# A change to a kernel

A Trainium2 kernel in raw Bass. Each change is traced through the code before it is run; then its result is given, and at the end why.

## The inputs

From the reference program:

~~~python
D_MODEL = 1024
BATCH = 1
SEQ = 512
DEPTH = 2
DEC_BATCH = 8
DEC_SEQ = 1
PAST_LEN = 2048
PAGE_SIZE = 128
N_EVEN = (DEPTH + 1) // 2
N_ODD = DEPTH // 2
D_FF = ((8 * D_MODEL // 3 + 127) // 128) * 128
RMS_EPS = 1e-6
ROPE_THETA = 10000.0
CHUNK = 128
Q_BLOCK = 128
RET_HEADS = 4
RET_DK = D_MODEL // 8
RET_DV = D_MODEL // 4
SSM_HEADS = 16
SSM_HEAD_DIM = 64
SSM_D_INNER = SSM_HEADS * SSM_HEAD_DIM
SSM_STATE = 64
SSM_GROUPS = 2
CONV_W = 4
CONV_DIM = SSM_D_INNER + 2 * SSM_GROUPS * SSM_STATE
HYB_IN = 2 * RET_HEADS * RET_DK + 2 * RET_HEADS * RET_DV + SSM_D_INNER + CONV_DIM + SSM_HEADS
HYB_MIX = RET_HEADS * RET_DV + SSM_D_INNER
MLA_HEADS = 16
Q_LORA = 512
KV_LORA = 256
QK_NOPE = 64
QK_ROPE = 32
V_DIM = 64
MLA_IN = Q_LORA + KV_LORA + QK_ROPE
MLA_SCALE = (QK_NOPE + QK_ROPE) ** -0.5
kernel_name = 'hybrid_retention_ssd_mla_macaron_step'
~~~

The reference program's inputs, by name, type and shape:

~~~text
x_prompt: float32 [1, 512, 1024]
x_sample: float32 [8, 1, 1024]
state_ret: float32 [1, 8, 4, 128, 256]
state_ssm: float32 [1, 8, 16, 64, 64]
state_conv: float32 [1, 8, 3, 1280]
cache_ckv: float32 [1, 160, 128, 256]
cache_krope: float32 [1, 160, 128, 32]
page_table: int32 [8, 16]
norm_ffn1: float32 [2, 1024]
ffn1_w_in: float32 [2, 1024, 5632]
ffn1_w_out: float32 [2, 2816, 1024]
norm_mix: float32 [2, 1024]
norm_ffn2: float32 [2, 1024]
ffn2_w_in: float32 [2, 1024, 5632]
ffn2_w_out: float32 [2, 2816, 1024]
hyb_w_in: float32 [1, 1024, 5392]
hyb_w_out: float32 [1, 2048, 1024]
hyb_conv_w: float32 [1, 4, 1280]
hyb_conv_b: float32 [1, 1280]
hyb_dt_bias: float32 [1, 16]
hyb_a_log: float32 [1, 16]
hyb_d_skip: float32 [1, 16]
hyb_norm_w: float32 [1, 1024]
mla_w_in: float32 [1, 1024, 800]
mla_q_norm_w: float32 [1, 512]
mla_kv_norm_w: float32 [1, 256]
mla_w_uq: float32 [1, 512, 1536]
mla_w_uk: float32 [1, 256, 16, 64]
mla_w_uv: float32 [1, 256, 16, 64]
mla_w_o: float32 [1, 1024, 1024]
final_norm_w: float32 [1024]
~~~

## The kernel

This version passes the check below. Parts that the changes do not touch are left out, as marked.

~~~python
import numpy as np
import concourse.bass as bass
from concourse import mybir
from contextlib import ExitStack
F32 = mybir.dt.float32
F32R = mybir.dt.float32r
I32 = mybir.dt.int32
ALU = mybir.AluOpType
ACT = mybir.ActivationFunctionType
AX = mybir.AxisListType
P = 128
D = 1024
KD = D // P
NP_ = 512
NS = 8
T = NP_ + NS
TH = T // 2
TQ = T // 4
NTT = NP_ // P
FF = 2816
KF = FF // P
# ... lines 22 to 25 left out
RH, RDK, RDV = 4, 128, 256
SH, SHD = 16, 64
CONV_W = 4
XBC = 10
MH, NOPE, ROPE, VD = 16, 64, 32, 64
QL, KVL = 512, 256
MLA_SCALE = (NOPE + ROPE) ** -0.5
NEG = -1e30
R = 4
CW = 4 * P
# ... lines 36 to 41 stand in the diff
V_COLS = 180
NORM_COL = [V_FFN1[0], V_MIX[0], V_FFN2[0], V_FFN1[1], V_MIX[1], V_FFN2[1], V_FINAL]
class Shared:
    pass
class Plan:
    def __init__(self):
        self.n, self.turns = 0, [0, 0]
        self.set_of, self.turn_of = {}, {}
        self.first, self.count = {}, {}
        self.chunks = []
        self.order = []
    def step(self, name, chunks=0, unused=0):
        s = self.n % 2
        self.set_of[name], self.turn_of[name] = s, self.turns[s]
        self.turns[s] += 1
        self.n += 1
        self.first[name], self.count[name] = len(self.chunks), chunks + unused
        for c in range(chunks):
            self.chunks.append((name, c == chunks - 1, True))
        for c in range(unused):
            self.chunks.append((name, False, False))
        self.order.append(name)
# ... lines 64 to 73 stand in the diff
        if ph in FFNS:
            ffn_steps(plan, ph)
        elif ph == "hyb":
            hyb_steps(plan)
        else:
            mla_steps(plan)
    plan.step("final stats")
    while len(plan.chunks) % R:
        plan.chunks.append(("pad", False, False))
    for _ in range(R):
        plan.chunks.append(("pad", False, False))
    return plan
STORES = {"hyb": 4, "mla": 2}
FFNS = ("a0", "b0", "a1", "b1")
PHASES = ("a0", "hyb", "b0", "a1", "mla", "b1")
# ... lines 89 to 96 left out
    for g, after in enumerate(("ssm xT0", "ssm xT1", "ssm prep")):
# ... lines 98 to 165 left out
def program(nc, io, phases=PHASES):
    plan = make_plan(phases)
# ... lines 168 to 170 left out
    def at(name, shape, offset, dtype=F32):
        return nc.alloc_sbuf_tensor_at(name, shape, dtype, offset=offset)
    def sb(name, shape, dtype=F32):
# ... lines 174 to 176 left out
    XT, _ = sb("residual", [P, KD, T])
    XHR, XH_OFF = sb("x_high", [P, KD, ROW], F32R)
    XLR, XL_OFF = sb("x_low", [P, KD, ROW], F32R)
    XH, XL = XHR[:, :, 0:T], XLR[:, :, 0:T]
    WRAW, _ = sb("w_raw", [P, R, CW])
    WH, WH_OFF = sb("w_high", [P, R, CW], F32R)
    WL, _ = sb("w_low", [P, R, CW], F32R)
    RSTD, RSTD_OFF = sb("rstd", [P, T])
    SQS, SQS_OFF = sb("square_sums", [P, T])
    cursor[0] += 4 * T
    SQT, SQT_OFF = sb("squares", [P, 2, T])
    VT, VT_OFF = sb("variance", [P, 4, TQ])
    GU, GU_OFF = sb("gate_up", [P, 2, 2, T])
    SGT, SG_OFF = sb("silu_gate", [P, 2, T])
    HT, HT_OFF = sb("hidden", [P, 2, T])
    PV, _ = sb("vectors", [P, V_COLS])
    CON, _ = sb("constants", [P, 5, P])
    REGION = cursor[0]
# ... lines 195 to 202 stand in the diff
    sem = lambda name: stack.enter_context(nc.semaphore(name))
    w_loaded = [sem(f"w_loaded{i}") for i in range(R)]
    w_high = sem("w_high_done")
    w_split = sem("w_split_done")
    w_used = sem("w_used")
    acc_full = [sem(f"acc_full{i}") for i in range(2)]
    acc_free = [sem(f"acc_free{i}") for i in range(2)]
# ... lines 210 to 214 left out
    xh_done, xl_done = sem("x_high_done"), sem("x_low_done")
    stats_full, spread_full = sem("norm_sums_full"), sem("rstd_spread")
    rcp_done, root_done, rstd_done = sem("rcp_done"), sem("root_done"), sem("rstd_done")
    silu_done, hid_done = sem("silu_done"), sem("hidden_done")
    hh_done, hl_done = sem("hidden_high_done"), sem("hidden_low_done")
    dve_seq, act_seq, pool_seq = sem("dve_seq"), sem("act_seq"), sem("pool_seq")
# ... lines 221 to 226 stand in the diff
        return PS[:, bank0(step):bank0(step) + banks, 0:TH]
    def halves(ap):
        return ap.rearrange("p (b t) -> p b t", b=2)
    def wait_full(eng, step, i=None):
        n = plan.turn_of[step] + 1
        eng.wait_ge(acc_full[plan.set_of[step]], n if i is None else n + i)
    def wait_free(eng, step, i=None):
        n = plan.turn_of[step] + 1
        eng.wait_ge(acc_free[plan.set_of[step]], n if i is None else n + i)
    def acquire(pe, step, i=None):
        n = plan.turn_of[step]
        if n:
            pe.wait_ge(acc_free[plan.set_of[step]], n if i is None else n + i)
    nn_of = {}
    for n, ph in enumerate(phases):
        nn_of[ph] = n
    NN = len(phases)
    norm_col = [NORM_COL[PHASES.index(ph)] for ph in phases] + [V_FINAL]
    ffn_index = {f: n for n, f in enumerate(ph for ph in phases if ph in FFNS)}
    def wait_stored(eng, f):
        n = nn_of[f]
        if n and phases[n - 1] in STORES:
            eng.wait_ge(out_stored, 16 * sum(STORES[ph] for ph in phases[:n] if ph in STORES))
    def slot_free(eng, n, i=None, used=0, split=0):
        if n < R:
            return
        step, last, real = plan.chunks[n - R]
        if not real:
            eng.wait_ge(w_split, n - R + 1 if i is None else split * i + (n - R + 1))
        elif last:
            wait_full(eng, step, i)
        else:
            k = plan.used_through(n - R)
            eng.wait_ge(w_used, k if i is None else used * i + k)
    def split_high(act, n, i=None, used=0, split=0, per_slot=0):
        slot = n % R
        k = 16 * (n // R + 1)
        act.wait_ge(w_loaded[slot], k if i is None else 16 * per_slot * i + k)
        slot_free(act, n, i, used, split)
        nc.scalar.activation(WH[:, slot, :], WRAW[:, slot, :], ACT.Copy).then_inc(w_high, 1)
    def split_low(dve, n, i=None, per=0):
        slot = n % R
        dve.wait_ge(w_high, n + 1 if i is None else per * i + (n + 1))
        nc.vector.tensor_tensor(WL[:, slot, :], WRAW[:, slot, :], WH[:, slot, :].bitcast(F32),
                                ALU.subtract).then_inc(w_split, 1)
    def gemm(pe, step, mtiles, ktiles, rhs, i=None, split=0, before_k=None, cols=TH):
        acquire(pe, step, i)
        first, b0 = plan.first[step], bank0(step)
        blocks = [(k, m) for k in range(ktiles) for m in range(mtiles)]
        for c in range((len(blocks) + 3) // 4):
            n = first + c
            slot = n % R
            for j, (k, m) in enumerate(blocks[4 * c:4 * c + 4]):
                if before_k and m == 0:
                    before_k(k)
                if j == 0:
                    pe.wait_ge(w_split, n + 1 if i is None else split * i + (n + 1))
                wh, wl = (w[:, slot, j * P:(j + 1) * P] for w in (WH, WL))
                xh, xl = rhs(k)
                for w, x, start, stop in ((wh, xh, k == 0, False), (wh, xl, False, False),
                                          (wl, xh, False, k == ktiles - 1)):
                    for half in range(2):
                        mm = nc.tensor.matmul(PS[:, b0 + 2 * m + half, 0:cols], w,
                                              x[:, half * cols:(half + 1) * cols], start=start, stop=stop)
            if 4 * c + 4 >= len(blocks):
# ... lines 292 to 297 stand in the diff
        terms = [SQS[:]]
        if nn == 0:
            terms = [SQ0[:, t, :] for t in range(KD)]
            pe.wait_ge(c_loaded, 16)
        if nn == NN:
            terms += [SQT[:, 0, :], SQT[:, 1, :]]
        b0 = bank0(step)
        for n, term in enumerate(terms):
            if nn == 0:
                pe.wait_ge(squares_done, n // 2 + 1)
            elif n:
                pe.wait_ge(squares_done, 4 * nn + 3 + n)
            else:
                pe.wait_ge(squares_added, 4 * nn - (1 if nn == NN else 0))
# ... lines 312 to 315 left out
    def pe_spread(pe, step, nn):
        pe.wait_ge(root_done, nn + 1)
        b0 = bank0(step)
# ... lines 319 to 324 left out
    def first_wait(pe, nn):
        return lambda k: pe.wait_ge(xl_done, KD * nn + k + 1)
    e = Shared()
    e.AFTER, e.GU, e.GU_OFF, e.IDENT, e.NEGM, e.ONES = AFTER, GU, GU_OFF, IDENT, NEGM, ONES
    e.PS, e.PV, e.REGION, e.RSTD, e.SQS_OFF, e.RSTD_OFF = PS, PV, REGION, RSTD, SQS_OFF, RSTD_OFF
    e.SQT_OFF, e.UPTO, e.VT_OFF, e.WH, e.WH_OFF, e.WL = SQT_OFF, UPTO, VT_OFF, WH, WH_OFF, WL
    e.XH, e.XH_OFF, e.XL, e.acc, e.acc_free = XH, XH_OFF, XL, acc, acc_free
    e.acc_full, e.acquire, e.at, e.bank0, e.first_wait = acc_full, acquire, at, bank0, first_wait
    e.gemm, e.halves, e.io, e.nc, e.nn_of = gemm, halves, io, nc, nn_of
    e.out_stored, e.pe_stats, e.phases, e.plan, e.sem = out_stored, pe_stats, phases, plan, sem
    e.w_split, e.w_used, e.wait_free, e.wait_full, e.x_rhs = w_split, w_used, wait_free, wait_full, x_rhs
# ... lines 336 to 338 left out
    block = stack.enter_context(nc.Block())
    @block.sync
    def _(sp):
        def chunk(n):
            if n >= R:
                sp.wait_ge(w_split, n + 1 - R)
            sp.dma_start(WRAW[:, n % R, :], io["weights"][n]).then_inc(w_loaded[n % R], 16)
        def weight_chunks(n0, n1):
# ... lines 347 to 350 left out
            if n1 // R - n0 // R > 1:
                with sp.Fori(n0 // R, n1 // R) as i:
                    for s in range(R):
                        sp.wait_ge(w_split, R * i + (s + 1 - R))
                        sp.dma_start(WRAW[:, s, :], io["weights"][bass.ds(R * i + s, 1)]
                                     .rearrange("a p n -> (a p) n")).then_inc(w_loaded[s], 16)
# ... lines 357 to 359 left out
        sp.dma_start(XT[:, 0, :], io["x"][:, 0, :]).then_inc(x_first, 16)
        chunk(0)
        sp.dma_start(XT[:, 1, :], io["x"][:, 1, :]).then_inc(x_loaded[0], 16)
        for pair in range(1, 4):
            tiles = slice(2 * pair, 2 * pair + 2)
            sp.dma_start(XT[:, tiles, :], io["x"][:, tiles, :]).then_inc(x_loaded[pair], 16)
# ... lines 366 to 370 left out
        for t in range(KD):
            sp.wait_ge(y_done, t + 1)
            sp.dma_start(io["y"][:, t, :], XT[:, t, :]).then_inc(y_stored, 16)
        for s in range(R):
            sp.wait_ge(w_loaded[s], 16 * (NCH // R))
        sp.wait_ge(y_stored, 16 * KD)
    @block.tensor
    def _(pe):
        def ffn(f):
            nn = nn_of[f]
# ... lines 381 to 396 stand in the diff
            nc.tensor.matmul(PS[:, b, 0:256], WARM[:, 0:P], WARM[:], start=True, stop=True)
        for ph in phases:
            if ph in FFNS:
                ffn(ph)
            elif ph == "hyb":
                hy.pe(pe)
            else:
                ml.pe(pe)
        acquire(pe, "final stats")
        pe_stats(pe, "final stats", NN)
        pe_spread(pe, "final stats", NN)
    @block.scalar
    def _(act):
        ahead = [0]
        def splits(k):
            for _ in range(k):
                split_high(act, ahead[0])
                ahead[0] += 1
        def squares(nn, pair):
            if nn == 0:
                nc.scalar.activation(SQ0[:, 2 * pair:2 * pair + 2, :], XT[:, 2 * pair:2 * pair + 2, :],
                                     ACT.Square).then_inc(squares_done, 1)
                return
            q = 4 * nn + pair - 4
            if q:
                act.wait_ge(squares_added, q)
            if nn and pair == 0:
                act.wait_ge(rstd_done, nn)
            if nn == NN and pair == 3:
                for m in range(2):
                    act.wait_ge(last_done, m + 1)
                    nc.scalar.activation(SQT[:, m, :], XT[:, 6 + m, :], ACT.Square).then_inc(squares_done, 1)
            else:
                nc.scalar.activation(SQT[:], XT[:, 2 * pair:2 * pair + 2, :], ACT.Square).then_inc(squares_done, 1)
        def highs(nn, pair, tiles=range(2)):
            for m in tiles:
                t = 2 * pair + m
                nc.scalar.activation(XH[:, t, :], XT[:, t, :], ACT.Copy,
                                     scale=PV[:, norm_col[nn] + t:norm_col[nn] + t + 1]).then_inc(xh_done, 1)
        def roots(nn):
            act.wait_ge(rcp_done, nn + 1)
            nc.scalar.activation(VT[:, 2, :], VT[:, 1, :], ACT.Sqrt).then_inc(root_done, 1)
        def stats(step, nn):
            roots(nn)
            act.wait_ge(spread_full, nn + 1)
            b0 = bank0(step)
# ... lines 443 to 493 stand in the diff
        act.wait_ge(v_loaded, 16)
        act.wait_ge(x_first, 16)
        highs(0, 0, range(1))
        splits(1)
        act.wait_ge(x_loaded[0], 16)
        highs(0, 0, range(1, 2))
        for pair in range(1, 4):
            act.wait_ge(x_loaded[pair], 16)
            highs(0, pair)
            splits(1)
        for pair in range(4):
            squares(0, pair)
        env = Shared()
        env.splits, env.squares, env.highs, env.stats = splits, squares, highs, stats
# ... lines 508 to 516 left out
    def _(dve):
        ahead = [0]
        seq = [0]
        def splits(k):
            for _ in range(k):
                split_low(dve, ahead[0])
                ahead[0] += 1
# ... lines 524 to 527 left out
        def lows(nn, pair, tiles=range(2)):
            for m in tiles:
                t = 2 * pair + m
                dve.wait_ge(xh_done, KD * nn + t + 1)
                nc.vector.scalar_tensor_tensor(XL[:, t, :], XT[:, t, :],
                                               PV[:, norm_col[nn] + t:norm_col[nn] + t + 1],
                                               XH[:, t, :].bitcast(F32), ALU.mult,
                                               ALU.subtract).then_inc(xl_done, 1)
        def stats(step, nn):
# ... lines 537 to 539 left out
            if nn == NN:
# ... lines 541 to 543 left out
        def rstd4():
            return halves(RSTD[:]).unsqueeze(1).broadcast_to([P, 2, 2, TH])
        def gate_up(f, g, i=None):
            step = (f, "in", g)
            wait_full(dve, step, i)
            out = GU[:, g % 2].rearrange("p m (b t) -> p (m b) t", b=2)
            for m in range(2):
# ... lines 551 to 570 stand in the diff
                for m in range(2):
                    x = halves(XT[:, 2 * pair + m, :])
                    ins = nc.vector.scalar_tensor_tensor(x, acc(step)[:, 2 * m:2 * m + 2, :], scale, x, ALU.mult, ALU.add)
                    ins.then_inc(acc_free[plan.set_of[step]] if m else last_done, 1)
                wait_free(dve, step)
                dve.sem_inc(last_done, 1)
                return
            x = XT[:, 2 * pair:2 * pair + 2, :].rearrange("p m (b t) -> p (m b) t", b=2)
            nc.vector.scalar_tensor_tensor(x, acc(step), scale, x, ALU.mult,
# ... lines 580 to 617 stand in the diff
        dve.wait_ge(x_first, 16)
        lows(0, 0, range(1))
        splits(1)
        dve.wait_ge(x_loaded[0], 16)
        lows(0, 0, range(1, 2))
        for pair in range(1, 4):
            dve.wait_ge(x_loaded[pair], 16)
            lows(0, pair)
            splits(1)
        env = Shared()
        env.splits, env.lows, env.stats, env.residual, env.link, env.seq = splits, lows, stats, residual, link, seq
# ... lines 629 to 642 left out
    def _(pool):
        pool.dma_start(CON[:], io["constants"]).then_inc(c_loaded, 16)
        halves_added = [0]
        def norm_sums(nn):
            for pair in range(4):
# ... lines 648 to 651 left out
                if pair == 0:
                    nc.gpsimd.tensor_tensor(SQS[:], SQT[:, 0, :], SQT[:, 1, :], ALU.add).then_inc(squares_added, 1)
                else:
                    pool.wait_ge(squares_added, q - 4)
                    nc.gpsimd.tensor_tensor(SQS[:], SQS[:], SQT[:, 0, :], ALU.add).then_inc(sum_half, 1)
                    halves_added[0] += 1
                    pool.wait_ge(sum_half, halves_added[0])
                    nc.gpsimd.tensor_tensor(SQS[:], SQS[:], SQT[:, 1, :], ALU.add).then_inc(squares_added, 1)
        stores = [0]
        env = Shared()
        env.norm_sums, env.stores = norm_sums, stores
        for ph in phases:
            if ph in FFNS:
                norm_sums(nn_of[ph] + 1)
            elif ph == "hyb":
                hy.pool(pool, env)
            else:
# ... lines 669 to 678 stand in the diff
def single(w):
    k = w.shape[0]
    return w.reshape(k // 512, 4, P, P).transpose(0, 2, 1, 3).reshape(-1, P, CW)
def columns(v):
    return v.reshape(-1, P).T
def lay_out(q, phases=PHASES):
    a = {k: np.asarray(v) for k, v in q.items()}
# ... lines 686 to 735 left out
def hyb_parts(e):
    nc, io, plan, at, sem, PS = e.nc, e.io, e.plan, e.at, e.sem, e.PS
    REGION, ZONE = e.REGION, e.RSTD_OFF
    IDENT, ONES, UPTO, AFTER, NEGM, PV, RSTD = e.IDENT, e.ONES, e.UPTO, e.AFTER, e.NEGM, e.PV, e.RSTD
    acc, bank0, halves = e.acc, e.bank0, e.halves
    wait_full, wait_free, acquire = e.wait_full, e.wait_free, e.acquire
    full = lambda step: e.acc_full[plan.set_of[step]]
    free = lambda step: e.acc_free[plan.set_of[step]]
    nn = e.nn_of["hyb"]
    before = e.phases[nn - 1] if nn else None
    XH, XL = e.XH, e.XL
# ... lines 747 to 757 left out
    RAW = at("qk_unrotated", [P, 2, 2, T], REGION + 41600)
# ... lines 759 to 817 left out
    loaded, conv_loaded, seg_loaded = sem("rope_tables_loaded"), sem("conv_state_loaded"), sem("decays_loaded")
# ... lines 819 to 844 left out
    def pe(pe):
        def transposes(step, items, waits=()):
# ... lines 847 to 1027 left out
        hin(16, before_k=e.first_wait(pe, nn))
        e.pe_stats(pe, ("hin", 16), nn)
        hin(21, before_k=e.spread_at(pe, 6, ("hin", 16), nn))
# ... lines 1031 to 1040 left out
        hin(18, before_k=dt_turns)
        hin(19, before_k=lambda k: pe.wait_ge(dtt_read, 1) if k == 0 else None)
# ... lines 1043 to 1045 left out
        hin(1, before_k=cumulative_logs)
# ... lines 1047 to 1141 left out
        hin(11, before_k=ret_sample_norm)
# ... lines 1143 to 1155 left out
    def act(act, a):
        def conv_group(g, last=False):
# ... lines 1158 to 1161 left out
            for m in range(2):
# ... lines 1163 to 1165 left out
                nc.scalar.activation(CACC[:, m, 0:NP_], CR[:, 2 * (g % 2) + m, 0:NP_], ACT.Identity, bias=bias,
                                     scale=w0).then_inc(tap_done, 1)
# ... lines 1168 to 1186 left out
        def choices():
            eye = lambda r0, r1, c0, n, w: IDENT[r0:r1, c0:c0 + n].unsqueeze(2).broadcast_to([r1 - r0, n, w])
            for r0, r1, c0 in ((0, 96, 64), (96, P, 96)):
                nc.scalar.activation(CUR[r0:r1, :].rearrange("p (h i) -> p h i", h=SH), eye(r0, r1, c0, SH, P), ACT.Copy,
                                     scale=-1.0)
# ... lines 1192 to 1217 left out
        nc.scalar.activation(DE[:], DE[:], ACT.Exp, scale=-1.0).then_inc(dt_exp, 1)
# ... lines 1219 to 1235 left out
        step = "ssm prep"
# ... lines 1237 to 1268 left out
        step = "ret sT"
# ... lines 1270 to 1332 left out
        for t in range(8):
# ... lines 1334 to 1336 left out
            nc.scalar.activation(YH[:, t, :], XS[:, t, :], ACT.Copy,
                                 scale=PV[:, V_HNORM + t:V_HNORM + t + 1]).then_inc(yh_done, 1)
# ... lines 1339 to 1343 left out
        for t in range(6):
# ... lines 1345 to 1347 left out
            nc.scalar.activation(XH[:, t, 0:NP_], OB[:, t, 0:NP_], ACT.Copy).then_inc(mh_done, 1)
# ... lines 1349 to 1351 left out
        nc.scalar.activation(XH[:, :, NP_:T], OB[:, :, NP_:T], ACT.Copy).then_inc(osh_done, 1)
        for t in range(6, 8):
            act.wait_ge(og_done, 2)
            nc.scalar.activation(XH[:, t, 0:NP_], OB[:, t, 0:NP_], ACT.Copy).then_inc(mh_done, 1)
        a.splits(1)
        for g in range(4):
            a.splits((2, 6, 6, 4)[g])
            if g == 3:
                for p in range(3):
                    act.wait_ge(e.w_used, plan.used_through(plan.first[("hout", 3)] + 4 + p))
# ... lines 1362 to 1367 left out
    def dve(dve, a):
# ... lines 1369 to 1395 left out
        def conv_samples():
# ... lines 1397 to 1402 left out
            nc.vector.tensor_tensor(SCV[:], SCV[:], TAP0[:], ALU.add).then_inc(scv_done, 1)
        def rotate(g, tiles=range(2)):
            wait_free(dve, ("hin", g))
            for m in tiles:
                t = 2 * g + m
                dst = (QT if t < 4 else KT)[:, t % 4, :]
                scale = 1.0 if t < 4 else RDK ** -0.5
                src = RAW[:, g % 2, m, :]
# ... lines 1411 to 1416 left out
                nc.vector.tensor_tensor(dst, dst, ROT[:, m, :], ALU.add).then_inc(rot_done, 1)
# ... lines 1418 to 1436 left out
        step = ("hin", 21)
# ... lines 1438 to 1452 left out
        nc.vector.tensor_tensor(DX[0:NS, NTT, :], PS[0:NS, b, 64:80], bias[0:NS], ALU.add).then_inc(dtt_read, 1)
# ... lines 1454 to 1488 left out
        dve.wait_ge(loaded, 32)
        nc.vector.tensor_tensor(CT[:], CT[:], RSTD[:], ALU.mult)
        link(nc.vector.tensor_tensor(SN[:], SN[:], RSTD[:], ALU.mult))
        for g in range(3):
            a.splits(2)
            if g == 1:
                dve.wait_ge(cum_high, 1)
                nc.vector.tensor_tensor(CUM[96:P].rearrange("p c i -> p (c i)"), PS[96:P, bank0("ssm xT0"), :],
                                        CUM[96:P].rearrange("p c i -> p (c i)").bitcast(F32), ALU.subtract).then_inc(cum_read, 1)
# ... lines 1498 to 1501 left out
        step = "ssm prep"
# ... lines 1503 to 1669 left out
        step = "ret norm"
# ... lines 1671 to 1680 left out
        step = "ssm norm"
# ... lines 1682 to 1686 left out
        step = "ret spread"
# ... lines 1688 to 1699 left out
        step = "ssm spread"
# ... lines 1701 to 1863 left out
def mla_parts(e):
    nc, io, plan, at, sem, PS = e.nc, e.io, e.plan, e.at, e.sem, e.PS
    REGION, GU_OFF, ZONE = e.REGION, e.GU_OFF, e.RSTD_OFF
    IDENT, NEGM, ONES, PV, RSTD = e.IDENT, e.NEGM, e.ONES, e.PV, e.RSTD
    acc, bank0, halves = e.acc, e.bank0, e.halves
    wait_full, wait_free, acquire = e.wait_full, e.wait_free, e.acquire
    full = lambda step: e.acc_full[plan.set_of[step]]
    free = lambda step: e.acc_free[plan.set_of[step]]
    nn = e.nn_of["mla"]
    before = e.phases[nn - 1] if nn else None
    XH, XL = e.XH, e.XL
# ... lines 1875 to 1928 left out
    loaded, wuk_loaded, wuv_loaded = sem("mla_tables_loaded"), sem("w_uk_loaded"), sem("w_uv_loaded")
# ... lines 1930 to 1943 left out
    OT_TILES = [(0, 4), (4, 7), (7, 8)]
# ... lines 1945 to 1948 left out
    SA, SB = PS[:, bank0(("att S", 1)) + 3, :], PS[:, bank0(("att TO", 0)) + 3, :]
    rl_done, scaled = sem("row_rcp_done"), sem("probs_scaled")
# ... lines 1951 to 1959 left out
    def pe(pe):
        def transposes(step, items, waits=()):
# ... lines 1962 to 1973 left out
        step = "mla cnorm"
# ... lines 1975 to 1993 left out
        for g in range(8):
            e.gemm(pe, ("uq", g), 2, 4, lambda k: (XQH[:, k, :], XQL[:, k, :]),
                   before_k=latent_spread if g == 0 else None)
        step = "smp qlat"
# ... lines 1998 to 2066 left out
        for g in range(4):
            e.gemm(pe, ("uk", g), 2, 2, lambda k: (CKH[:, k, :], CKL[:, k, :]), cols=NP_ // 2,
                   before_k=(lambda k: pe.wait_ge(ck_done, k + 1)) if g == 0 else None)
        for g in range(2):
# ... lines 2071 to 2073 left out
            for ct in range(2):
                n = plan.first[step] + ct
                pe.wait_ge(e.w_split, n + 1)
                for tt in range(NTT):
                    kh, kl = (k[:, ct, tt * P:(tt + 1) * P] for k in (CKH, CKL))
                    wh, wl = e.WH[:, n % R, :], e.WL[:, n % R, :]
# ... lines 2080 to 2100 left out
        def values(h):
            m = h // 2 - 1
            lo, hi = PS[:, bank0(("att TO", h)) + 2, 256:512], SB[:, 256:512]
# ... lines 2104 to 2142 left out
        step = "smp T"
# ... lines 2144 to 2150 left out
        step = "smp O"
# ... lines 2152 to 2160 left out
        def wo_first():
            step = ("wo", 0)
            acquire(pe, step)
            b0 = bank0(step)
            for half in range(2):
                cols = slice(half * TH, (half + 1) * TH)
                if half:
                    pe.wait_ge(ol_done, 4)
                for k in range(KD):
                    n = plan.first[step] + k // 2
                    for m in range(2):
# ... lines 2172 to 2176 left out
                        wh, wl = (w[:, n % R, j * P:(j + 1) * P] for w in (e.WH, e.WL))
# ... lines 2178 to 2184 left out
    def act(act, a):
# ... lines 2186 to 2189 left out
        for g in range(2):
# ... lines 2191 to 2195 left out
            for m in range(2):
                t = 2 * g + m
                nc.scalar.activation(XQH[:, t, :], CQF[:, t, :], ACT.Copy,
                                     scale=PV[:, V_QNORM + t:V_QNORM + t + 1]).then_inc(xqh_done, 1)
# ... lines 2200 to 2215 left out
        step = "smp qlat"
# ... lines 2217 to 2261 left out
        def turned_high(v):
            t0, t1 = OT_TILES[v]
# ... lines 2264 to 2337 left out
        step = ("min", 3)
# ... lines 2339 to 2343 left out
        step = "mla cnorm"
# ... lines 2345 to 2455 left out
        step = "smp qT"
# ... lines 2457 to 2500 left out
        step = "smp T"
# ... lines 2502 to 2508 left out
        step = "smp O"
# ... lines 2510 to 2566 left out
    half = ROPE // 2
# ... lines 2568 to 2601 left out
    return tuple(np.ascontiguousarray(g) for g in got)
~~~

## The check

Each version is built for the chip and then run in the instruction-level simulator with its race detector on. The run must end, and the outputs must be finite and agree with the reference within bounds. A version can fail by a data race, a semaphore race, a deadlock, NaN or inf, wrong values, a read of memory that it has not written, or a refusal by the build. The simulator fills memory that was never written with NaN and refuses most reads of bytes that still belong to an earlier tile.

## Change 1, to the kernel above

~~~diff
--- before.py
+++ after.py
@@ -36,6 +36,11 @@
 BLOB = 2 * KVL + ROPE
 SCRATCH = 8192
 ROW = 576
+SECTIONS = ((0, 12), (12, 22))
+FIRST_S = 4
+S_GROUPS = [g for lo, hi in SECTIONS for g in range(max(lo, FIRST_S), hi, 2)]
+KFS = max(hi - lo for lo, hi in SECTIONS)
+T_ORDER = (0, 2, 1, 3)
 V_FFN1, V_MIX, V_FFN2 = (0, 24), (8, 32), (16, 40)
 V_FINAL, V_CONVW, V_CONVB, V_DSKIP, V_HNORM, V_QNORM, V_KVNORM, V_DTB, V_ALOG, V_KEND = 48, 56, 96, 106, 114, 122, 126, 128, 144, 160
 V_SEL = 176
@@ -64,10 +69,11 @@
     def used_through(self, n):
         return sum(1 for _, last, used in self.chunks[:n + 1] if used and not last)
 def ffn_steps(plan, f):
-    for g in range(KF):
-        plan.step((f, "in", g), 4)
-    for g in range(4):
-        plan.step((f, "out", g), 11, 1)
+    for (lo, hi), name in zip(SECTIONS, ("mid", "out")):
+        for g in range(lo, hi):
+            plan.step((f, "in", g), 4)
+        for g in range(4):
+            plan.step((f, name, g), (hi - lo) // 2)
 def make_plan(phases):
     plan = Plan()
     for ph in phases:
@@ -195,8 +201,20 @@
     IDENT, ONES, UPTO, AFTER, NEGM = (CON[:, i, :] for i in range(5))
     WARM = at("warm_up", [P, 256], GU_OFF)
     HH_OFF = (REGION + 127) // 256 * 256 + 128
-    HH = at("hidden_high", [P, KF, ROW], HH_OFF, F32R)[:, :, 0:T]
-    HL = at("hidden_low", [P, KF, ROW], HH_OFF + (KF * ROW * 4 + 255) // 256 * 256, F32R)[:, :, 0:T]
+    HL_OFF = HH_OFF + KFS * ROW * 4
+    TM_OFF = HL_OFF + KFS * ROW * 4
+    SM_OFF = TM_OFF + 2 * 4 * 2 * ROW * 4
+    SR_OFF = SM_OFF + 2 * 3 * CW * 4
+    HH = at("hidden_high", [P, KFS, ROW], HH_OFF, F32R)[:, :, 0:T]
+    HL = at("hidden_low", [P, KFS, ROW], HL_OFF, F32R)[:, :, 0:T]
+    XG = at("x_scaled", [P, KD, T], HH_OFF + 4 * ROW * 4)
+    TR = at("x_sums", [P, 4, 2, T], HL_OFF + 4 * ROW * 4)
+    TMH = at("x_sums_high", [P, 4, 2, ROW], TM_OFF, F32R)[:, :, :, 0:T]
+    TML = at("x_sums_low", [P, 4, 2, ROW], TM_OFF + 4 * 2 * ROW * 4, F32R)[:, :, :, 0:T]
+    SMH = at("w_sums_high", [P, 3, CW], SM_OFF, F32R)
+    SML = at("w_sums_low", [P, 3, CW], SM_OFF + 3 * CW * 4, F32R)
+    SR = at("w_sums", [P, 2, CW], SR_OFF)
+    XU = at("partial_products", [P, 3, TH], SQT_OFF)
     SQ0 = at("first_squares", [P, KD, T], REGION + (2 * KF - KD) * T * 4)
     PS = nc.alloc_psum_tensor("psum", [P, 8, 512], F32)
     stack = ExitStack()
@@ -221,6 +239,10 @@
     out_stored = sem("outputs_stored")
     y_done, y_stored = sem("y_done"), sem("y_stored")
     last_done = sem("last_residual_done")
+    x_scaled, x_summed = sem("x_scaled_or_sum_high_done"), sem("x_sum_or_sum_low_done")
+    s_sum, s_high, s_low = sem("w_sums_done"), sem("w_sums_high_done"), sem("w_sums_low_done")
+    product_done, copied = sem("product_5_6_3_done"), sem("product_1_5_6_copied")
+    evicted = sem("up_half_gate_added_scaled")
     def bank0(step):
         return 4 * plan.set_of[step]
     def acc(step, banks=4):
@@ -292,6 +314,45 @@
                 mm.then_inc(acc_full[plan.set_of[step]], 1)
             else:
                 mm.then_inc(w_used, 1)
+    def count(eng, s, n, i=None, per=1):
+        eng.wait_ge(s, n if i is None else per * i + n)
+    def s_index(f, g):
+        return len(S_GROUPS) * ffn_index[f] + S_GROUPS.index(g)
+    def strassen(pe, f, g, i=None):
+        step = (f, "in", g)
+        acquire(pe, step, i)
+        n, b0, j = plan.first[step], bank0(step), s_index(f, g)
+        zb, yb, xb = b0, b0 + 1, b0 + 2
+        def ring(c):
+            count(pe, w_split, n + c + 1, i, 8)
+            return WH[:, (n + c) % R, :], WL[:, (n + c) % R, :]
+        def sums(s):
+            count(pe, s_low, 3 * j + s + 1, i, 3)
+            return SMH[:, s, :], SML[:, s, :]
+        def block(r, half):
+            cols = slice(half * TH, (half + 1) * TH)
+            return lambda kp: (XH[:, 2 * kp + r, cols], XL[:, 2 * kp + r, cols])
+        def tsum(t):
+            cols = lambda kp: slice(kp % 2 * TH, (kp % 2 + 1) * TH)
+            return lambda kp: (TMH[:, t, kp // 2, cols(kp)], TML[:, t, kp // 2, cols(kp)])
+        def product(bank, w, rhs, fresh):
+            for kp in range(4):
+                wh, wl = (v[:, kp * P:(kp + 1) * P] for v in w)
+                xh, xl = rhs(kp)
+                nc.tensor.matmul(PS[:, bank, 0:TH], wh, xh, start=fresh and kp == 0, stop=False, skip_group_check=True)
+                nc.tensor.matmul(PS[:, bank, 0:TH], wh, xl, start=False, stop=False, skip_group_check=True)
+                mm = nc.tensor.matmul(PS[:, bank, 0:TH], wl, xh, start=False, stop=kp == 3, skip_group_check=True)
+            return mm
+        product(xb, ring(0), block(0, 0), True).then_inc(w_used, 1)
+        product(yb, sums(0), tsum(0), True).then_inc(product_done, 1)
+        count(pe, copied, 3 * j + 1, i, 3)
+        product(xb, sums(1), tsum(1), False).then_inc(product_done, 1)
+        product(zb, ring(1), block(1, 0), True).then_inc(w_used, 1)
+        count(pe, copied, 3 * j + 3, i, 3)
+        product(xb, ring(2), tsum(2), False).then_inc(w_used, 1)
+        product(yb, sums(2), block(1, 1), False).then_inc(product_done, 1)
+        count(pe, evicted, 3 * j + 1, i, 3)
+        product(xb, ring(3), tsum(3), False).then_inc(acc_full[plan.set_of[step]], 1)
     def x_rhs(k):
         return XH[:, k, :], XL[:, k, :]
     def pe_stats(pe, step, nn):
@@ -381,16 +442,20 @@
             gemm(pe, (f, "in", 0), 2, KD, x_rhs, before_k=first_wait(pe, nn))
             pe_stats(pe, (f, "in", 0), nn)
             gemm(pe, (f, "in", 1), 2, KD, x_rhs, before_k=spread_at(pe, 3, (f, "in", 0), nn))
-            with pe.Fori(0, (KF - 2) // 2) as i:
-                for g in (2, 3):
-                    gemm(pe, (f, "in", g), 2, KD, x_rhs, i, 8)
-            done = KF * (ffn_index[f] + 1)
+            done = KF * ffn_index[f]
             h_rhs = lambda k: (HH[:, k, :], HL[:, k, :])
-            for g in (0, 1):
-                gemm(pe, (f, "out", g), 2, KF, h_rhs,
-                     before_k=(lambda k: pe.wait_ge(hl_done, done - KF + k + 1)) if g == 0 else None)
-            for g in (2, 3):
-                gemm(pe, (f, "out", g), 2, KF, h_rhs)
+            for (lo, hi), name in zip(SECTIONS, ("mid", "out")):
+                g0 = max(lo, FIRST_S)
+                for g in range(2 if lo == 0 else lo, g0):
+                    gemm(pe, (f, "in", g), 2, KD, x_rhs)
+                if lo == 0:
+                    pe.wait_ge(x_summed, 8 * (ffn_index[f] + 1))
+                with pe.Fori(0, (hi - g0) // 2) as i:
+                    strassen(pe, f, g0, i)
+                    gemm(pe, (f, "in", g0 + 1), 2, KD, x_rhs, i, 8)
+                for g in range(4):
+                    gemm(pe, (f, name, g), 2, hi - lo, h_rhs,
+                         before_k=(lambda k: pe.wait_ge(hl_done, done + lo + k + 1)) if g == 0 else None)
         pe.wait_ge(table_set, 2)
         b = bank0((phases[0], "in", 1)) if phases[0] in FFNS else 4
         for _ in range(6):
@@ -443,51 +508,120 @@
             nc.scalar.activation(RSTD[:].rearrange("p (q t) -> p q t", q=4), PS[:, b0:b0 + 4, TH:TH + TQ],
                                  ACT.Copy).then_inc(rstd_done, 1)
         def silu(f, g, i=None):
-            wait_free(act, (f, "in", g), i)
+            if g in S_GROUPS:
+                count(act, evicted, 3 * s_index(f, g) + 3, i, 3)
+            else:
+                wait_free(act, (f, "in", g), i)
             nc.scalar.activation(SGT[:, g % 2, :], GU[:, g % 2, 0, :], ACT.Silu).then_inc(silu_done, 1)
         def hidden_high(f, g, i=None):
             n = KF * ffn_index[f] + g + 1
-            act.wait_ge(hid_done, n if i is None else 2 * i + n)
-            out = HH[:, g, :] if i is None else HH[:, bass.ds(2 * i + g, 1), :]
+            count(act, hid_done, n, i, 2)
+            tile = g - (SECTIONS[1][0] if g >= SECTIONS[1][0] else 0)
+            out = HH[:, tile, :] if i is None else HH[:, bass.ds(2 * i + tile, 1), :]
             src = HT[:, g % 2, :] if i is None else HT[:, g % 2:g % 2 + 1, :]
             nc.scalar.activation(out, src, ACT.Copy).then_inc(hh_done, 1)
+        def scaled(f, tiles):
+            for t in tiles:
+                c = norm_col[nn_of[f]] + t
+                nc.scalar.activation(XG[:, t, :], XT[:, t, :], ACT.Copy, scale=PV[:, c:c + 1]).then_inc(x_scaled, 1)
+        def t_highs(f, *turns):
+            for turn in turns:
+                t = T_ORDER[turn]
+                act.wait_ge(x_summed, 8 * ffn_index[f] + turn + 1)
+                nc.scalar.activation(TMH[:, t], TR[:, t], ACT.Copy).then_inc(x_scaled, 1)
+        def copy_partial(f, g, i, bank, out, done, n, per):
+            count(act, done, n, i, per)
+            nc.scalar.activation(XU[:, out, :], PS[:, bank0((f, "in", g)) + bank, 0:TH], ACT.Copy).then_inc(copied, 1)
+        def sum_high(f, g, s, i=None):
+            count(act, s_sum, 4 * s_index(f, g) + (1, 2, 4)[s], i, 4)
+            nc.scalar.activation(SMH[:, s, :], SR[:, s % 2 if s < 2 else 1, :], ACT.Copy).then_inc(s_high, 1)
+        def prepare(f, g, i=None):
+            n = plan.first[(f, "in", g)]
+            high = lambda c: split_high(act, n + c, i, 6, 8, 2)
+            high(0)
+            sum_high(f, g, 0, i)
+            sum_high(f, g, 1, i)
+            high(1)
+            count(act, s_sum, 4 * s_index(f, g) + 3, i, 4)
+            high(2)
+            sum_high(f, g, 2, i)
+        def group_pair(f, g, i=None, before=True, after=True):
+            n, j = plan.first[(f, "in", g)], s_index(f, g)
+            high = lambda c: split_high(act, n + c, i, 6, 8, 2)
+            high(3)
+            copy_partial(f, g, i, 2, 0, w_used, plan.used_through(n), 6)
+            if before:
+                silu(f, g - 1, i)
+            high(4)
+            copy_partial(f, g, i, 1, 2, product_done, 3 * j + 1, 3)
+            if before:
+                hidden_high(f, g - 1, i)
+            copy_partial(f, g, i, 2, 1, product_done, 3 * j + 2, 3)
+            high(5)
+            high(6)
+            high(7)
+            silu(f, g, i)
+            hidden_high(f, g, i)
+            if after:
+                prepare(f, g + 2, i)
         def ffn(f):
             nn = nn_of[f]
-            for g in (0, 1):
+            for g in range(FIRST_S - 1):
                 splits(2 if g else 4)
                 if g == 0:
                     stats((f, "in", 0), nn)
+                if g == 1:
+                    scaled(f, range(0, 4))
+                if g == 2:
+                    t_highs(f, 0, 1)
                 silu(f, g)
                 if g:
                     splits(1)
                 else:
                     wait_stored(act, f)
+                if g == 1:
+                    scaled(f, range(4, 6))
+                if g == 2:
+                    t_highs(f, 2)
                 hidden_high(f, g)
                 if g:
                     splits(1)
-            base = ahead[0]
-            with act.Fori(0, (KF - 2) // 2) as i:
-                for g in (2, 3):
-                    n = base + 4 * (g - 2)
-                    go = lambda m: split_high(act, m, i, 6, 8, 2)
-                    go(n)
-                    go(n + 1)
-                    silu(f, g, i)
-                    go(n + 2)
-                    hidden_high(f, g, i)
-                    go(n + 3)
-            ahead[0] += 4 * (KF - 2)
-            for g in range(4):
-                splits(10)
-                if nn + 1 < NN or g < 3:
-                    wait_free(act, (f, "out", g))
-                squares(nn + 1, g)
-                if nn + 1 < NN:
-                    splits(1)
-                    highs(nn + 1, g)
-                    splits(1)
-                elif g < 3:
-                    splits(2)
+                if g == 1:
+                    scaled(f, range(6, 8))
+                if g == 2:
+                    t_highs(f, 3)
+            for (lo, hi), name in zip(SECTIONS, ("mid", "out")):
+                g0 = max(lo, FIRST_S)
+                last = hi - 2
+                prepare(f, g0)
+                if lo:
+                    group_pair(f, g0, before=False)
+                    g0 += 2
+                with act.Fori(0, (last - g0) // 2) as i:
+                    group_pair(f, g0, i)
+                group_pair(f, last, after=False)
+                ahead[0] = plan.first[(f, name, 0)]
+                splits(2)
+                silu(f, hi - 1)
+                splits(1)
+                hidden_high(f, hi - 1)
+                splits(1)
+                chunks = (hi - lo) // 2
+                for g in range(4):
+                    if name == "mid":
+                        splits(chunks - 1 if g < 3 else chunks - 4)
+                        if g < 3:
+                            splits(1)
+                        continue
+                    splits(chunks - 1)
+                    if nn + 1 < NN or g < 3:
+                        wait_free(act, (f, "out", g))
+                    squares(nn + 1, g)
+                    if nn + 1 < NN:
+                        splits(1)
+                        highs(nn + 1, g)
+                    elif g < 3:
+                        splits(1)
         act.dma_start(PV[:], io["vectors"]).then_inc(v_loaded, 16)
         act.wait_ge(table_set, 1)
         nc.scalar.activation(VT[:, 1, 0:1], VT[:, 0, 0:1], ACT.Copy)
@@ -551,20 +685,103 @@
                 ins = nc.vector.tensor_tensor(out[:, 2 * m:2 * m + 2, :], acc(step)[:, 2 * m:2 * m + 2, :],
                                               halves(RSTD[:]), ALU.mult)
             ins.then_inc(acc_free[plan.set_of[step]], 1)
+        def up_second(f, g, i=None):
+            j = s_index(f, g)
+            out = GU[:, g % 2, 1, TH:T]
+            count(dve, w_used, plan.used_through(plan.first[(f, "in", g)] + 2), i, 6)
+            count(dve, copied, 3 * j + 2, i, 3)
+            nc.vector.tensor_tensor(out, PS[:, bank0((f, "in", g)) + 2, 0:TH], XU[:, 2, :], ALU.add).then_inc(evicted, 1)
+            count(dve, evicted, 3 * j + 1, i, 3)
+            nc.vector.tensor_tensor(out, out, RSTD[:, TH:T], ALU.mult)
+        def gate(f, g, i=None):
+            j = s_index(f, g)
+            out = GU[:, g % 2, 0, :]
+            count(dve, product_done, 3 * j + 3, i, 3)
+            count(dve, copied, 3 * j + 3, i, 3)
+            nc.vector.tensor_tensor(halves(out), acc((f, "in", g))[:, 0:2, :], XU[:, 0:2, :], ALU.add).then_inc(evicted, 1)
+            count(dve, evicted, 3 * j + 2, i, 3)
+            nc.vector.tensor_tensor(out, out, RSTD[:], ALU.mult).then_inc(evicted, 1)
+        def up_first(f, g, i=None):
+            step = (f, "in", g)
+            wait_full(dve, step, i)
+            nc.vector.tensor_tensor(GU[:, g % 2, 1, 0:TH], PS[:, bank0(step) + 2, 0:TH], RSTD[:, 0:TH],
+                                    ALU.mult).then_inc(acc_free[plan.set_of[step]], 1)
         def product(f, g, i=None):
-            n = KF * ffn_index[f] + g + 1
-            dve.wait_ge(silu_done, n if i is None else 2 * i + n)
+            count(dve, silu_done, KF * ffn_index[f] + g + 1, i, 2)
             nc.vector.tensor_tensor(HT[:, g % 2, :], SGT[:, g % 2, :], GU[:, g % 2, 1, :],
                                     ALU.mult).then_inc(hid_done, 1)
         def hidden_low(f, g, i=None):
-            n = KF * ffn_index[f] + g + 1
-            dve.wait_ge(hh_done, n if i is None else 2 * i + n)
+            count(dve, hh_done, KF * ffn_index[f] + g + 1, i, 2)
+            t = g - (SECTIONS[1][0] if g >= SECTIONS[1][0] else 0)
             if i is None:
-                out, hi, src = HL[:, g, :], HH[:, g, :], HT[:, g % 2, :]
+                out, hi, src = HL[:, t, :], HH[:, t, :], HT[:, g % 2, :]
             else:
-                tile = bass.ds(2 * i + g, 1)
+                tile = bass.ds(2 * i + t, 1)
                 out, hi, src = HL[:, tile, :], HH[:, tile, :], HT[:, g % 2:g % 2 + 1, :]
             nc.vector.tensor_tensor(out, src, hi.bitcast(F32), ALU.subtract).then_inc(hl_done, 1)
+        def t_sums(f):
+            n = 8 * ffn_index[f]
+            b11, b12 = XG[:, 0:KD:2, 0:TH], XG[:, 0:KD:2, TH:T]
+            b21, b22 = XG[:, 1:KD:2, 0:TH], XG[:, 1:KD:2, TH:T]
+            t1, t2, t3, t4 = (TR[:, t].rearrange("p a (b t) -> p (a b) t", b=2) for t in range(4))
+            dve.wait_ge(x_scaled, 12 * ffn_index[f] + KD)
+            nc.vector.tensor_tensor(t1, b12, b11, ALU.subtract).then_inc(x_summed, 1)
+            nc.vector.tensor_tensor(t3, b12, b22, ALU.subtract).then_inc(x_summed, 1)
+            dve.wait_ge(x_summed, n + 1)
+            nc.vector.tensor_tensor(t2, b22, t1, ALU.subtract).then_inc(x_summed, 1)
+            dve.wait_ge(x_summed, n + 3)
+            nc.vector.tensor_tensor(t4, b21, t2, ALU.subtract).then_inc(x_summed, 1)
+        def t_lows(f, *turns):
+            for turn in turns:
+                t = T_ORDER[turn]
+                dve.wait_ge(x_scaled, 12 * ffn_index[f] + KD + turn + 1)
+                nc.vector.tensor_tensor(TML[:, t], TR[:, t], TMH[:, t].bitcast(F32), ALU.subtract).then_inc(x_summed, 1)
+        def sum_low(f, g, s, i=None):
+            count(dve, s_high, 3 * s_index(f, g) + s + 1, i, 3)
+            nc.vector.tensor_tensor(SML[:, s, :], SR[:, s % 2 if s < 2 else 1, :], SMH[:, s, :].bitcast(F32),
+                                    ALU.subtract).then_inc(s_low, 1)
+        def prepare(f, g, i=None):
+            n, j = plan.first[(f, "in", g)], s_index(f, g)
+            a11, a12, a21, a22 = (WRAW[:, (n + c) % R, :] for c in range(4))
+            loaded = lambda c: count(dve, w_loaded[(n + c) % R], 16 * ((n + c) // R + 1), i, 32)
+            low = lambda c: split_low(dve, n + c, i, 8)
+            loaded(2)
+            loaded(3)
+            nc.vector.tensor_tensor(SR[:, 0, :], a21, a22, ALU.add).then_inc(s_sum, 1)
+            loaded(0)
+            count(dve, s_sum, 4 * j + 1, i, 4)
+            nc.vector.tensor_tensor(SR[:, 1, :], SR[:, 0, :], a11, ALU.subtract).then_inc(s_sum, 1)
+            nc.vector.tensor_tensor(a21, a21, a11, ALU.subtract).then_inc(s_sum, 1)
+            low(0)
+            sum_low(f, g, 0, i)
+            sum_low(f, g, 1, i)
+            loaded(1)
+            nc.vector.tensor_tensor(SR[:, 1, :], a12, SR[:, 1, :], ALU.subtract).then_inc(s_sum, 1)
+            low(1)
+            low(2)
+            sum_low(f, g, 2, i)
+        def group_pair(f, g, i=None, before=None, after=True):
+            n = plan.first[(f, "in", g)]
+            low = lambda c: split_low(dve, n + c, i, 8)
+            if before:
+                residual(before, before[2], 0.5)
+            else:
+                gate_up(f, g - 1, i)
+            low(3)
+            low(4)
+            if not before:
+                product(f, g - 1, i)
+                hidden_low(f, g - 1, i)
+            low(5)
+            up_second(f, g, i)
+            low(6)
+            gate(f, g, i)
+            up_first(f, g, i)
+            low(7)
+            product(f, g, i)
+            hidden_low(f, g, i)
+            if after:
+                prepare(f, g + 2, i)
         def residual(step, pair, scale):
             wait_full(dve, step)
             if step == (phases[-1], "out", 3):
@@ -580,38 +797,58 @@
                                            ALU.add).then_inc(acc_free[plan.set_of[step]], 1)
         def ffn(f):
             nn = nn_of[f]
-            for g in (0, 1):
+            for g in range(FIRST_S - 1):
                 splits(2 if g else 4)
                 if g == 0:
                     stats((f, "in", 0), nn)
                 gate_up(f, g)
+                if g == 2:
+                    t_lows(f, 0, 1)
                 if g:
                     splits(1)
                 product(f, g)
+                if g == 2:
+                    t_lows(f, 2)
                 if g:
                     splits(1)
                 else:
                     wait_stored(dve, f)
                 hidden_low(f, g)
-            base = ahead[0]
-            with dve.Fori(0, (KF - 2) // 2) as i:
-                for g in (2, 3):
-                    n = base + 4 * (g - 2)
-                    split_low(dve, n, i, 8)
-                    split_low(dve, n + 1, i, 8)
-                    gate_up(f, g, i)
-                    split_low(dve, n + 2, i, 8)
-                    product(f, g, i)
-                    split_low(dve, n + 3, i, 8)
-                    hidden_low(f, g, i)
-            ahead[0] += 4 * (KF - 2)
-            for g in range(4):
-                splits(10)
-                residual((f, "out", g), g, 0.5)
-                if nn + 1 < NN or g < 3:
-                    splits(2)
-                if nn + 1 < NN:
-                    lows(nn + 1, g)
+                if g == 1:
+                    t_sums(f)
+                if g == 2:
+                    t_lows(f, 3)
+            for (lo, hi), name in zip(SECTIONS, ("mid", "out")):
+                g0 = max(lo, FIRST_S)
+                last = hi - 2
+                prepare(f, g0)
+                if lo:
+                    group_pair(f, g0, before=(f, "mid", 3))
+                    g0 += 2
+                with dve.Fori(0, (last - g0) // 2) as i:
+                    group_pair(f, g0, i)
+                group_pair(f, last, after=False)
+                ahead[0] = plan.first[(f, name, 0)]
+                splits(2)
+                gate_up(f, hi - 1)
+                splits(1)
+                product(f, hi - 1)
+                splits(1)
+                hidden_low(f, hi - 1)
+                chunks = (hi - lo) // 2
+                for g in range(4):
+                    if name == "mid":
+                        splits(chunks - 1 if g < 3 else chunks - 4)
+                        if g < 3:
+                            residual((f, "mid", g), g, 0.5)
+                            splits(1)
+                        continue
+                    splits(chunks - 1)
+                    residual((f, "out", g), g, 0.5)
+                    if nn + 1 < NN or g < 3:
+                        splits(1)
+                    if nn + 1 < NN:
+                        lows(nn + 1, g)
         nc.vector.memset(VT[:, 0, 0:1], 0.0).then_inc(table_set, 1)
         nc.vector.memset(WARM[:], 0.0).then_inc(table_set, 1)
         dve.wait_ge(v_loaded, 16)
@@ -669,10 +906,15 @@
                 ml.pool(pool, env)
     stack.close()
 def ffn_chunks(w_in, w_out):
-    a = w_in.reshape(4, 2, P, 2, KF, P).transpose(4, 0, 2, 1, 3, 5).reshape(-1, P, CW)
+    v = w_in.reshape(4, 2, P, 2, KF, P)
+    plain = v.transpose(4, 0, 2, 1, 3, 5).reshape(KF, -1, P, CW)
+    blocks = v.transpose(4, 3, 1, 2, 0, 5).reshape(KF, -1, P, CW)
     b = w_out.reshape(11, 2, P, 4, 2, P).transpose(3, 0, 2, 1, 4, 5).reshape(4, 11, P, CW)
-    b = np.concatenate([b, np.zeros((4, 1, P, CW), b.dtype)], 1).reshape(-1, P, CW)
-    return [a, b]
+    out = []
+    for lo, hi in SECTIONS:
+        out += [blocks[g] if g in S_GROUPS else plain[g] for g in range(lo, hi)]
+        out.append(b[:, lo // 2:hi // 2].reshape(-1, P, CW))
+    return out
 def pairs(w):
     k, n = w.shape
     return w.reshape(k // 256, 2, P, n // 256, 2, P).transpose(3, 0, 2, 1, 4, 5).reshape(-1, P, CW)
~~~

### Trace

1. The diff, in order.
- Constants: SECTIONS 0-12 and 12-22, S_GROUPS 4,6,8,10,12,...,20, KFS 12.
- Plan: "mid" steps of 6 chunks, "out" steps of 5.
- SBUF: HH/HL at 12 tiles, new XG, TR, TMH, TML, SMH, SML, SR, XU (on SQT).
- Semaphores: x_scaled, x_summed, s_sum, s_high, s_low, product_done, copied, evicted.
- PE: `strassen` and new section loops.
- ACT: scaled, t_highs, copy_partial, sum_high, prepare, group_pair.
- DVE: t_sums, t_lows, up_second, gate, up_first, prepare, group_pair, mid residuals.
- Host: a blocked weight layout for the S groups.

2. Space. HH and HL take 12*2304 = 27648 each, TM 36864, SM 12288, SR 4096: 108544 bytes. The old pair took about 101376. The printed tensors below REGION sum to 110480 without alignment. Together that is 219024; adding 8192 of scratch, if it sits below, gives 227216, against 229376. `sb` is left out, so its padding cannot be added. Nothing printed overflows.

3. Is the algebra right? `blocks` gives chunks a11, a12 (gate, even and odd k tiles), a21, a22 (up). SR0 = a21+a22, SR1 = SR0-a11, then a12-SR1. Slot 2 becomes a21-a11. T1 = b12-b11, T2 = b22-T1, the third is b12-b22, the fourth b21-T2. Bank xb holds P1, then P1+P6, then +P7, then -P4, which is C21. yb holds P5+P3, zb P2. up_second adds XU[2] = P5 to U3: C22. gate gives P2+P1 and P5+P3+U2. All four blocks are right, the two sign flips cancelling in pairs.

4. Are XG, TR and SQ0 aliases safe? XG lies over HH tiles 4 onward; hidden_high(4) waits hid_done, after t_sums. TR lies over HL tiles 4 onward; hidden_low(4) follows t_lows and waits for ACT after t_highs. SQ0 ends at REGION+91520 and overlaps TML, written in g==2; PE read SQ0 in pe_stats before in 1, which DVE has already seen full. XU needs 3120 of 4160 bytes, and earlier SQT readers precede stats. Closed.

5. Chunk counts. ACT starts 4 ahead; three groups of 4 give 16 = first chunk of group 4. A pair splits 8. Section 0: Fori runs (10-4)/2 = 3 trips for 4, 6, 8, then 10. Mid: 4+6*3+2 = 24. Section 1: pair 12, trips 14, 16, 18, then 20. Out: 4 + 4*5 = 24 = 20 + 4 ahead. The last phase splits 23, within 20 plus at least 4 pads. w_used rises 3+3 = 6 per pair, matching `split_high(act, n + c, i, 6, 8, 2)`.

6. Can it lock up? ACT: high(3), copy xb, silu(g-1), high(4), copy yb, hidden_high(g-1), copy xb, high(5..7). The first copy needs ring(0), split in prepare. high(4) needs ring(0) used. DVE reaches product(g-1) after low(4), so hidden_high gets its input. PE waits copied 3j+3, then ring(2). high(6) needs chunk n+2 used. high(7) waits full, which needs evicted 3j+1 from up_second, and DVE waits only for high(5) before it. No cycle.

7. PSUM banks. ACT reads xb while PE writes yb; PE waits `copied, 3*j + 1` before touching xb again. The other two copies finish before ring(2). up_second reads xb while PE may write yb; PE waits evicted before ring(3). gate reads banks 0 and 1 while PE writes bank 2. Clean.

8. Weight sums. SR[:,1] is rewritten only after sum_low(1) waited s_high, so ACT has read it. low(2) reads the changed a21 after w_high, and ACT's high(2) waited s_sum 4j+3. SP reloads a slot only after w_split, and low(0) comes after both uses of a11. SMH and SML are rewritten after the full wait of their pair. Closed.

9. The GU path in an S group. Which completion proves the up half written before `product(f, g, i)` reads `GU[:, g % 2, 1, :]`? The second half is written by the unsignalled multiply in up_second. gate's last multiply, later on the same DVE FIFO, increments evicted to 3j+3; ACT's silu waits that, and product waits silu_done. That half is ordered.

10. The first half is written by up_first: `GU[:, g % 2, 1, 0:TH] ... .then_inc(acc_free[...], 1)`. It comes after gate, so evicted 3j+3 does not cover it. Does anything between cover it? Next on DVE is low(7), waiting w_high for n+8. ACT's high(7) looks at chunk n+3, the last of the step, so it waits acc_full, a PE event. silu(g) waits evicted 3j+3 only: the diff swaps wait_free out for S groups. product then waits silu_done. No wait sees acc_free from up_first, nor w_split from low(7), on this path. First trip, f = 0: g = 4, j = 0: silu waits evicted 3, product waits silu_done 5; both can be met with up_first still in flight.

11. Does DVE order close it? The Trainium skill's VectorE page says the pipeline flush is no data-visibility fence and a same-engine read after write wants a semaphore. It also reports that one intervening DVE op removed the stale read in its measurement, and low(7) is one. That is an observation about silicon values, not an ordering edge. The changed code itself waits in the like case: t2 waits `x_summed, n + 1` although t3 stands between it and t1, and up_second waits evicted before its in-place multiply. The plain groups stay covered, since their silu still uses wait_free after gate_up.

12. Later uses. hidden_low waits hh_done, HT and SGT reuse are covered by hid_done and silu_done, and section 1's HH tile 0 is written after in 12 is full, hence after the mid reads.

13. Weighing. Algebra, counts, banks and the lock-up question close. What stays open is the read in product of the half that up_first wrote, present at every S group from group 4 on, with no semaphore between. Values would most likely be right, so a detector report comes first: a data race in SBUF on GU. The doubt is whether the detector takes an intervening DVE instruction as ordering.

Verdict before the run: it fails with a data race (chance of passing: 35 in 100).

### Result

The version failed with a data race.

~~~text
RaceCondition: Single-core race (core 0)
READ(gate_up_59) without proper synchronization with prior op WRITE(gate_up_59) which is DVE instruction #71, but this READ is only synchronized with DVE instructions through #70.
Prior Instruction I-18458 : DVE TensorTensor wait:S[acc_full0]>=R[DVE_tmp_18455] out=[dt.float32@gate_up_59_set+520:[[2080, 128], [1, 260]]] in=[dt.float32@psum_set+1024:[[4096, 128], [1, 260]], dt.float32@rstd_55_set:[[520, 128], [1, 260]]] op=AluOpType.mult  update:S[acc_free0]++1
Current Instruction I-18466 : DVE TensorTensor wait:S[silu_done]>=R[DVE_tmp_18463] out=[dt.float32@hidden_61_set:[[1040, 128], [1, 520]]] in=[dt.float32@silu_gate_60_set:[[1040, 128], [1, 520]], dt.float32@gate_up_59_set+520:[[2080, 128], [1, 520]]] op=AluOpType.mult  update:S[hidden_done]++1
~~~

## Trying a fix

Step 10 found it: write #71 is `up_first` (update `acc_free0`), the reader is `product`, whose `silu_done` wait reaches only #70, the last multiply of `gate`. `product` must wait for that `acc_free` count; putting the wait in `silu` would also hold back the activation.

~~~diff
--- before.py
+++ after.py
@@ -708,4 +708,6 @@
                                     ALU.mult).then_inc(acc_free[plan.set_of[step]], 1)
         def product(f, g, i=None):
+            if g in S_GROUPS:
+                wait_free(dve, (f, "in", g), i)
             count(dve, silu_done, KF * ffn_index[f] + g + 1, i, 2)
             nc.vector.tensor_tensor(HT[:, g % 2, :], SGT[:, g % 2, :], GU[:, g % 2, 1, :],
~~~

The wait covers `up_first` and everything before it on DVE. Each trip holds one step of each set, so the count grows by one per `i`, as in `wait_full`. `up_first` is issued before the wait, so no cycle arises. No space changes. The other handoffs traced close; the remaining risk is a fault later than group 4, likely where left-out tensors of `hyb` or `mla` share the enlarged region. Chance of passing: 75 in 100.

The patched version passed the check.

The run confirms that the wait in `product` cures the fault: it adds the missing edge and no wider one. It gives up only letting `product` start before `up_first` completes; ACT's early `silu` and the change itself stay whole. The printed lines show no second place to mend. The forecast's worry about left-out `hyb` and `mla` tensors was a guess, and the run met no such fault. The patched version was not run on a chip.

## Why change 1 failed

The deciding rule comes from the message: program order on DVE does not complete a write, and a wait covers only what was issued up to the signal that it counts. Before the change these lines were protected because `silu` waited `acc_free`, which `gate_up` raises after its last multiply. The skill's measurement quoted in step 11 makes harm on a chip unlikely, since `low(7)` intervenes, but the failing version was not run on a chip.

The trace in hindsight. Step 10 decided it: `silu`'s wait at 3j+3 stops one instruction short of `up_first`. Its figures for the first trip, `evicted` 3 and `silu_done` 5, recount correctly. Step 9 rightly cleared the second half, whose multiply precedes `gate`'s signalled one.

The bytes in step 2 (110480 and 108544) and the split counts in step 5 (24, 24 and 23) recount correctly.

The doubt in steps 11 and 13 is settled: the checker does not take an intervening DVE instruction as ordering. Step 2's space total was left open by the unprinted body of `sb`. The patched version passed, which settles for this build and simulator that the kernel fits and ends. The trace named no second fault, and none showed.

To carry over. When a change moves a consumer's wait from a group's final completion semaphore to an earlier one, list every write issued after the new signal, and check that each later reader, even on the same VectorE queue, waits, directly or through another engine's wait, on an increment attached to that write or to a later compute instruction or explicit drain of its engine, or sent after that drain, or, on the same engine, follows an explicit drain, or that a draining barrier of both engines stands between.
